# A change to a kernel

A Trainium2 kernel in Tile for eight cores. Each change is traced through the code before it is run; then its result is given, and at the end why.

## The inputs

From the reference program:

~~~python
D_MODEL = 2048
BATCH = 1
SEQ = 256
DEPTH = 1
CHUNK = 64
Q_BLOCK = 128
N_MEM = 256
EPS = 1e-6
ROPE_THETA = 500000.0
FOX_HEADS = 8
FOX_DIM = 128
FOX_W = FOX_HEADS * FOX_DIM
DIFF_HEADS = 4
DIFF_QK_DIM = 64
DIFF_V_DIM = 2 * DIFF_QK_DIM
DIFF_QK_W = DIFF_HEADS * 2 * DIFF_QK_DIM
DIFF_V_W = DIFF_HEADS * DIFF_V_DIM
ROPE_DIM = DIFF_QK_DIM // 4
MEM_HEADS = 4
MEM_DIM = 128
MEM_W = MEM_HEADS * MEM_DIM
D_FF = 5632
IN_SIZES = (FOX_W, FOX_W, FOX_W, FOX_HEADS, DIFF_QK_W, DIFF_QK_W, DIFF_V_W, MEM_W)
D_IN = sum(IN_SIZES)
kernel_name = 'hybrid_gated_fox_diffattn_macaron_block'
_drawn_inputs = setup_float32
def setup_float32(seed: int = 0) -> dict:
    key = jax.random.key(0)
    ks = iter(jax.random.split(key, 48))
    L = DEPTH
    def nrm(shape, fan_in):
        return jax.random.normal(next(ks), shape, jnp.float32) * fan_in ** -0.5
    def gain(n):
        return 1.0 + 0.05 * jax.random.normal(next(ks), (L, n), jnp.float32)
    return {
        'x': jax.random.normal(next(ks), (BATCH, SEQ, D_MODEL), jnp.float32),
        'mem': jax.random.normal(next(ks), (BATCH, N_MEM, D_MODEL), jnp.float32),
        'ffn1_pre_g': gain(D_MODEL),
        'ffn1_w_gate': nrm((L, D_MODEL, D_FF), D_MODEL),
        'ffn1_w_up': nrm((L, D_MODEL, D_FF), D_MODEL),
        'ffn1_w_down': nrm((L, D_FF, D_MODEL), D_FF),
        'ffn1_post_g': gain(D_MODEL),
        'mix_pre_g': gain(D_MODEL),
        'w_in': nrm((L, D_MODEL, D_IN), D_MODEL),
        'fox_f_bias': jax.random.uniform(next(ks), (L, FOX_HEADS), jnp.float32, 1.0, 4.0),
        'diff_lambda_q1': 0.1 * jax.random.normal(next(ks), (L, DIFF_QK_DIM), jnp.float32),
        'diff_lambda_k1': 0.1 * jax.random.normal(next(ks), (L, DIFF_QK_DIM), jnp.float32),
        'diff_lambda_q2': 0.1 * jax.random.normal(next(ks), (L, DIFF_QK_DIM), jnp.float32),
        'diff_lambda_k2': 0.1 * jax.random.normal(next(ks), (L, DIFF_QK_DIM), jnp.float32),
        'diff_head_g': gain(DIFF_V_DIM),
        'mem_norm_g': gain(D_MODEL),
        'w_mem_kv': nrm((L, D_MODEL, 2 * MEM_W), D_MODEL),
        'w_branch_fox': nrm((L, FOX_W, D_MODEL), FOX_W),
        'w_branch_diff': nrm((L, DIFF_V_W, D_MODEL), DIFF_V_W),
        'w_branch_mem': nrm((L, MEM_W, D_MODEL), MEM_W),
        'w_merge_gate': nrm((L, D_MODEL, 3 * D_MODEL), D_MODEL),
        'b_merge_gate': 0.02 * jax.random.normal(next(ks), (L, 3 * D_MODEL), jnp.float32),
        'w_out': nrm((L, D_MODEL, D_MODEL), D_MODEL),
        'mix_post_g': gain(D_MODEL),
        'ffn2_pre_g': gain(D_MODEL),
        'ffn2_w_gate': nrm((L, D_MODEL, D_FF), D_MODEL),
        'ffn2_w_up': nrm((L, D_MODEL, D_FF), D_MODEL),
        'ffn2_w_down': nrm((L, D_FF, D_MODEL), D_FF),
        'ffn2_post_g': gain(D_MODEL),
    }
def setup_float32(seed=0):
    import zlib
    import numpy as np
    out = dict(_drawn_inputs(seed))
    spreads = {}
    factors = {'diff_lambda_q1': 200.0,
     'mem_norm_g': 8.0,
     'b_merge_gate': 8.0,
     'ffn2_post_g': 3.466,
     'diff_lambda_q2': 64.0,
     'diff_lambda_k2': 64.0,
     'diff_head_g': 8.0,
     'fox_f_bias': 3.739}
    for name, (base, spread) in spreads.items():
        noise = np.random.default_rng([zlib.crc32(name.encode()), seed]).standard_normal(out[name].shape)
        drawn = base * np.exp(spread * noise) if base else spread * noise
        out[name] = __import__('jax').numpy.asarray(drawn.astype(out[name].dtype))
    for name, factor in factors.items():
        out[name] = (out[name] * factor).astype(out[name].dtype)
    return out
def setup_inputs():
    return {k: jnp.asarray(v).astype(jnp.bfloat16) for k, v in setup_float32(0).items()}
~~~

## The kernel

This version passes the check below. Parts that the changes do not touch are left out, as marked.

~~~python
import numpy as np
import ml_dtypes
from concourse import mybir
import concourse.bass as bass
BF = mybir.dt.bfloat16
F32 = mybir.dt.float32
AF = mybir.ActivationFunctionType
ALU = mybir.AluOpType
AX = mybir.AxisListType
CORES = ("core_a", "core_b", "hbm")
GROUPS = [list(range(8))]
EPS = 1e-6
NEG = -1e30
P = 128
J = 16
FL = 704
def input_shard_spec():
    col = (None, None, CORES)
    row = (None, CORES, None)
    return {
        "ffn1_w_gate": col,
        "ffn1_w_up": col,
# ... lines 23 to 32 left out
def _tables():
    bf = ml_dtypes.bfloat16
    p = np.arange(P)
    ident = np.eye(P)
    rot = np.zeros((P, P))
    for blk in (0, 64):
        for d in range(8):
            rot[blk + d + 8, blk + d] = -1.0
            rot[blk + d, blk + d + 8] = 1.0
    ones = np.ones((P, P))
    causal = np.where(p[None, :] <= p[:, None], 0.0, NEG)
    sel = (p[:, None] % 16 == np.arange(16)[None, :]).astype(float)
    upper = np.where(p[:, None] <= p[None, :], 1.0, 0.0)
    same_t = (p[:, None] // 8 == p[None, :] // 8) / 2048.0
    cb = np.concatenate([ident, rot, ones, sel, upper, same_t], axis=1).astype(bf)
    pos = np.arange(256, dtype=np.float32)
    inv = (np.float32(500000.0) ** (-np.arange(0, 16, 2, dtype=np.float32) / np.float32(16))).astype(np.float32)
    ang = (pos[:, None] * inv[None, :]).astype(np.float32)
    cos, sin = np.cos(ang).T, np.sin(ang).T
    scal = np.zeros((8, P, 24), np.float32)
    cs = np.zeros((8, P, 2, 256), np.float32)
    um = np.zeros((8, P, 3, P), np.float32)
    for r in range(8):
        cs[r, :, 0] = 1.0
# ... lines 57 to 64 left out
        else:
# ... lines 66 to 71 left out
            scal[r, :, 2] = 1.0
            scal[r, :, 4] = 0.8
            scal[r, :, 5] = -0.5
            um[r, :, 0] = np.where(p[None, :] // 64 <= p[:, None] // 64, 0.0, NEG)
    return dict(
        cb=cb,
        scal=scal.reshape(8 * P, 24),
        cs=cs.reshape(8 * P, 512),
        um=um.reshape(8 * P, 384).astype(bf),
    )
class Interleaver:
    def __init__(self, free_banks):
        self.t = 0.0
        self.events = {}
        self.tasks = []
        self.free_banks = free_banks
    def add(self, gen, prio):
        self.tasks.append([gen, 0.0, None, prio])
    def fire(self, name, delay=0.0):
        self.events[name] = self.t + delay
    def run(self):
        while self.tasks:
            best = None
            for task in self.tasks:
                gen, ready, cond, prio = task
                if cond is not None:
                    if cond[0] == "ev":
                        if cond[1] not in self.events:
                            continue
                        ready = max(ready, self.events[cond[1]])
                    elif len(self.free_banks) < cond[1]:
                        continue
                key = (0, prio) if ready <= self.t else (1, ready)
                if best is None or key < best[0]:
                    best = (key, ready, task)
            assert best is not None, "no task can run"
            _, ready, task = best
            self.t = max(self.t, ready)
            task[2] = None
            try:
                kind, val = next(task[0]); print("IL", round(self.t), task[0].__name__, task[3], kind, val, len(self.free_banks))
            except StopIteration:
                self.tasks.remove(task)
                continue
            if kind == "pe":
                self.t += val
                task[1] = self.t
            elif kind == "wait":
                task[1] = self.t + val
            elif kind == "until":
                task[1] = val
            elif kind == "prio":
                task[3] = val
            else:
                task[1] = self.t
                task[2] = (kind, val)
def kernel(tc, ins, outs):
    engines = {mybir.EngineType.PE, mybir.EngineType.Activation, mybir.EngineType.DVE, mybir.EngineType.SP}
    with tc.sbuf_pool(name="sb", bufs=1) as pool, tc.psum_pool(name="ps", bufs=1) as pp:
        with tc.sbuf_pool(name="wp", bufs=1) as wp:
            with tc.manual_schedule(engines=engines):
                _body(tc, ins, outs, pool, pp, wp)
def _body(tc, ins, outs, pool, pp, wp):
    nc = tc.nc
    out = outs[0]
    tabs = {k: nc.inline_tensor(v, name=f"tab_{k}") for k, v in _tables().items()}
    sp = nc.sync
    gq = nc.gpsimd
    mm = nc.tensor.matmul
    COL = 0.515
    free_banks = list(range(8))
    il = Interleaver(free_banks)
    held = {}
    def bank(shape, name, dt=F32):
        assert free_banks, "no free PSUM bank for " + name
        i = free_banks.pop(0)
        cnt[0] += 1
        t = pp.tile(shape, dt, name=f"{name}_{cnt[0]}", tag=f"b{i}")
        held[id(t)] = (i, t)
        return t
    def free(t):
        free_banks.append(held.pop(id(t))[0])
    cnt = [0]
    def sb(shape, dt, name, tag=None, bufs=None):
        cnt[0] += 1
        n = f"{name}_{cnt[0]}"
        return pool.tile(shape, dt, name=n, tag=tag or n, bufs=bufs)
    def big(name, tag):
        return sb([P, 4096], BF, name, tag=tag)
    def mid(shape, name):
        return sb(shape, BF, name, tag="mid", bufs=3)
    def wt(shape, dt, name, offset):
        cnt[0] += 1
        return wp.tile(shape, dt, name=f"{name}_{cnt[0]}", offset=offset)
    YB = 8 * 4 * FL * 2
    DB = 2 * YB
    table = [None]
    def need(name):
        if table[0] != name:
            nc.scalar.preload_act_table_set(name)
            table[0] = name
    NLE, SILU = "natural_log_exp_and_others", "silu_and_others"
    def act(dst, src, func, **kw):
        if func in (AF.Exp, AF.Ln):
            need(NLE)
        elif func == AF.Silu:
            need(SILU)
        return nc.scalar.activation(dst, src, func, **kw)
    V = nc.vector
    loads = []
    DEPTH = 4
    def load(dst, src, depth=None):
        d = sp.dma_start(out=dst, in_=src)
        loads.append(d)
        if depth and len(loads) > depth:
            tc.add_manual_dep(
                d.ins,
                loads[-1 - depth].ins.name,
                mybir.DependencyInfo(mybir.DependencyClass.Sync, mybir.DependencyReason.DATA),
                reason="short queue ahead of the exchanges",
            )
        return d
    xt = big("x", "bigA")
    xv = xt[:].rearrange("p (h f) -> p h f", h=2)
    xsrc = ins["x"][0].rearrange("(h p) f -> p h f", h=2)
    def load_x(c):
        load(xv[:, :, c * 512 : c * 512 + 512], xsrc[:, :, c * 512 : c * 512 + 512])
# ... lines 199 to 236 left out
    def load_gu(wg, wu, base, order, tiles, depth=None, before=None):
        gv = ins[wg][0].rearrange("(j p) f -> p j f", p=P)
        uv = ins[wu][0].rearrange("(j p) f -> p j f", p=P)
        for c in order:
            if before:
                before(c)
            t = wt([P, 2, 2 * FL], BF, f"{wg}{c}", base + c * 8 * FL)
            for q in (0, 1) if c == 0 and not depth else (slice(0, 2),):
                load(t[:, q, 0:FL], gv[:, 2 * c : 2 * c + 2, :][:, q, :], depth)
                load(t[:, q, FL:], uv[:, 2 * c : 2 * c + 2, :][:, q, :], depth)
            tiles[c] = t
    def load_down(wn, tiles, depth=None):
        for n in range(4):
            t = wt([P, 6, 512], BF, f"{wn}{n}", DB + n * 6144)
            cols = slice(n * 512, n * 512 + 512)
            load(t[64:128, 0, :], ins[wn][0, 0:64, cols], depth)
            wv = ins[wn][0, 64:704, cols].rearrange("(u p) f -> p u f", p=P)
            for u in (0, 2, 4) if depth else (0,):
                n_u = min(2, 5 - u) if depth else 5
                load(t[:, 1 + u : 1 + u + n_u, :], wv[:, u : u + n_u, :], depth)
            tiles[n] = t
    gu1, wd1 = [None] * 8, [None] * 4
    memh = []
    def before_gu1(c):
        if c in (2, 4, 5):
            load_x({2: 1, 4: 2, 5: 3}[c])
        if c == 5:
            for h in range(2):
                t = wt([P, 2048], BF, "mem", YB + 33024 + h * 4096)
                load(t[:], ins["mem"][0, h * 128 : h * 128 + 128, :])
                memh.append(t[:])
# ... lines 268 to 276 left out
    def load_win(slot, n, off):
        for j in range(0, 16, 4):
            load(win[:, j : j + 4, slot * P : slot * P + n], wiv[:, j : j + 4, bass.ds(off, n)], DEPTH)
# ... lines 280 to 321 left out
    free(wps)
    def rstd_into(dst, src):
        act(dst, src, AF.Ln, bias=epst[:])
        act(dst, dst, AF.Exp, scale=-0.5)
    def transpose_step(src, diags, gain, dst, j2, blk):
        ps = bank([P, 2, 256], "tp")
        for q in range(2):
            for h in range(2):
                mm(ps[:, q, h * 128 : h * 128 + 128], lhsT=blk(src[h], j2 * 2 + q), rhs=diags[h][:, 0:P], start=True, stop=True)
        for q in range(2):
            j = j2 * 2 + q
            if q == 0:
                act(dst[:, j, :], ps[:, q, :], AF.Copy, scale=gain[:, j : j + 1])
            else:
                V.tensor_scalar(dst[:, j, :], ps[:, q, :], gain[:, j : j + 1], None, op0=ALU.mult)
        free(ps)
    def gu_lhs(gu, j, m):
        w = gu[j // 2][:, j % 2, :]
        o = 640 if m == 10 else (m % 2) * 768 + (m // 2) * P
        return w[:, o : o + P]
    h1 = big("h1", "bigB")
    h1v = h1[:].rearrange("p (j t) -> p j t", j=J)
# ... lines 344 to 355 left out
    def x_step(j2):
        transpose_step(xs_, idents, g1T, h1v, j2, lambda s, j: s[:, j * P : j * P + P])
        if j2 % 2 == 1:
            c = j2 // 2
            cols = slice(c * 512, c * 512 + 512)
            act(xjk[:, 0:512], xs_[0][:, cols], AF.Square, accum_out=xss[:, 0, c : c + 1])
            V.scalar_tensor_tensor(xjk[:, 1024:1536], xs_[1][:, cols], 1.0, xs_[1][:, cols], op0=ALU.mult, op1=ALU.mult, accum_out=xss[:, 1, c : c + 1])
    def scale_diag(sums, dg):
        xr = sb([P, 2], F32, "xrs")
        V.tensor_reduce(xr[:], sums[:], axis=AX.X, op=ALU.add)
        V.tensor_scalar(xr[:], xr[:], 1.0 / 2048, None, op0=ALU.mult)
        rstd_into(xr[:], xr[:])
        for h in range(2):
            V.tensor_scalar(dg[:, h, :], ident, xr[:, h : h + 1], None, op0=ALU.mult)
    def scale_bcast(dst, dg):
        yield "banks", 1
        rps = bank([P, 2, P], "rbc")
        for h in range(2):
            mm(rps[:, h, :], lhsT=onesf[:], rhs=dg[:, h, :], start=True, stop=True)
        act(dst, rps[:].rearrange("p h t -> p (h t)"), AF.Copy)
        free(rps)
        yield "pe", 500
    def transpose_gains():
        gps = bank([P, 1024], "gps", BF)
        nc.tensor.transpose(gps[:, 0:71], grow[0:71, :], ident[0:71, 0:71])
        V.tensor_copy(gT[:], gps[:, 0:71])
        free(gps)
        V.scalar_tensor_tensor(ag_s[:], hg, scal[:, 4:5], scal[:, 3:4], op0=ALU.mult, op1=ALU.add)
        V.tensor_copy(fbs[:], fb8[:])
# ... lines 385 to 389 left out
    def gate_up(gu, moving, order, ko, ac, sl):
        yield "banks", 3
        bk = [bank([P, 4, P], "gu2") for _ in range(3)]
        def one(m, i):
            mm(
                bk[m // 4][:, m % 4, :],
                lhsT=gu_lhs(gu, order[i], m),
                rhs=moving(order[i]),
                start=(i == 0 and m % 4 == 0),
                stop=(i == J - 1),
                skip_group_check=True,
            )
        for i in range(ko):
            for m in range(11):
                one(m, i)
            yield "pe", 11 * 128 * COL
        need(SILU)
        for b in (2, 0, 1):
            nm = min(4, 11 - 4 * b)
            for m in range(4 * b, 4 * b + nm):
                for i in range(ko, J):
                    one(m, i)
                    if i % 8 == 7:
                        yield "pe", min(8, J - ko) * 128 * COL
            v = bk[b]
            if b == 2:
                act(sl[64:128, 4, :], v[0:64, 0, :], AF.Silu)
                act(sl[0:64, 5, :], v[64:128, 0, :], AF.Silu)
                act(sl[64:128, 5, :], v[0:64, 2, :], AF.Silu)
                V.tensor_tensor(ac[:, 5, :], sl[:, 5, :], v[:, 1, :], op=ALU.mult)
            else:
                k = 2 * b
                act(sl[64:128, k : k + 2, :], v[0:64, 0:4:2, :], AF.Silu)
                act(sl[0:64, k + 1 : k + 3, :], v[64:128, 0:4:2, :], AF.Silu)
                if b == 0:
                    V.tensor_tensor(ac[64:128, 0, :], sl[64:128, 0, :], bk[2][64:128, 2, :], op=ALU.mult)
                    V.tensor_tensor(ac[:, 1, :], sl[:, 1, :], v[:, 1, :], op=ALU.mult)
                else:
                    V.tensor_tensor(ac[:, 2, :], sl[:, 2, :], bk[0][:, 3, :], op=ALU.mult)
                    V.tensor_tensor(ac[:, 3:5, :], sl[:, 3:5, :], v[:, 1:4:2, :], op=ALU.mult)
        for t in bk:
            free(t)
    gbanks = [bank([P, 2, 256], "gu") for _ in range(6)]
    KO = 12
# ... lines 434 to 437 left out
    def gu_mm(j, m, start, stop):
        mm(gbanks[m // 2][:, m % 2, :], lhsT=gu_lhs(gu1, j, m), rhs=h1v[:, j, :], start=start, stop=stop, skip_group_check=True)
    def done(gen):
        for _ in gen:
            pass
# ... lines 443 to 466 left out
    for k in (5, 0, 1, 2, 3, 4):
        nm = 1 if k == 5 else 2
        for m in range(2 * k, 2 * k + nm):
            for j in range(KO, J):
                gu_mm(j, m, False, j == J - 1)
        gu = sb([P, 2, 256], BF, "gus", tag="xg" if k == 5 else ("t1", "t2", "gexp")[k % 3], bufs=1)
        V.tensor_tensor(gu[:, 0:nm, :], gbanks[k][:, 0:nm, :], rbc[:].unsqueeze(1).to_broadcast([P, nm, 256]), op=ALU.mult)
        free(gbanks[k])
# ... lines 475 to 495 left out
    def evac(ps, dst, n):
        o = n * 512
        if n == 3:
            act(dst[:, o : o + 256], ps[:, 0:256], AF.Copy)
            V.tensor_copy(dst[:, o + 256 : o + 512], ps[:, 256:512])
        elif n % 2 == 1:
            act(dst[:, o : o + 512], ps[:], AF.Copy)
        else:
            V.tensor_copy(dst[:, o : o + 512], ps[:])
        free(ps)
    def down(actv, wd, h, arrive=None):
        part = sb([P, 2048], BF, "part", tag="xch", bufs=4)
        recv = sb([P, 2048], BF, "recv", tag="xch", bufs=4)
        for n in range(4):
            if arrive:
                yield "until", arrive(n)
            yield "banks", 1
            ps = bank([P, 512], "dn")
            for k in range(6):
                p0 = 64 if k == 0 else 0
                mm(ps[:], lhsT=actv[p0:, k, :], rhs=wd[n][p0:, k, :], start=(k == 0), stop=(k == 5))
                if k == 2:
                    yield "pe", 3 * 512 * COL
            evac(ps, part, n)
            if n == 3:
                all_to_all(part, recv, h)
            yield "pe", 3 * 512 * COL
        return recv
    def all_to_all(part, recv, h):
        with tc.collective(replica_groups=GROUPS, shared_outs=[recv[:]], sems=1, stream=f"a2a{h}") as cc:
            (r,) = cc.sems
            inc = 0
            for i in range(2):
                cols = slice(i * 1024, i * 1024 + 1024)
                inc += cc.remote_dma_broadcast_einops(
                    recv[:, cols], part[:, cols], remote_sem=r, rearrange="R (S p) f -> S (R p) f", sizes=dict(S=8, p=16)
                )
            cc.wait_inc(r, inc, acquire=[recv[:]])
    def all_gather(dst, src, stream):
        with tc.collective(replica_groups=GROUPS, shared_outs=[dst], sems=1, stream=stream) as cc:
            (r,) = cc.sems
            inc = cc.remote_dma_broadcast_einops(dst, src, remote_sem=r, repeat="R p f -> S p R f")
            cc.wait_inc(r, inc, acquire=[dst])
    A2A_NS, AG_NS = 4800, 4000
    def square_sum(src, name):
        sq = sb([P, 256], BF, name, tag="sq", bufs=2)
        act(sq[:], src, AF.Square)
        yield "wait", 600
        yield "banks", 1
        ps = bank([P, 512], "ms")
        for j in range(J):
            mm(ps[:, 0:16], lhsT=mean2048[:], rhs=sq[:, j * 16 : j * 16 + 16], start=(j == 0), stop=(j == J - 1))
        r = sb([P, 16], F32, "rstd", tag="rstd", bufs=4)
        rstd_into(r[:], ps[:, 0:16])
        free(ps)
        yield "pe", 250
        return r
    def bc_j(r):
        return r[:].unsqueeze(1).to_broadcast([P, 16, 16])
    def bc_t(g):
        return g.unsqueeze(2).to_broadcast([P, 16, 16])
    def jt(ap):
        return ap.rearrange("p (j t) -> p j t", j=16)
    def post_norm(recv, xres, gpost, gpre, factor, name):
        yield "banks", 2
        ps = bank([P, 512], "rs")
        for j in range(J):
            mm(ps[:, j * 16 : j * 16 + 16], lhsT=recv[:, j * P : j * P + P], rhs=sel, start=True, stop=True)
        yield "pe", 250
        y = ps[:, 0:256]
        yg = sb([P, 256], F32, "yg", tag="yg", bufs=1)
        V.scalar_tensor_tensor(jt(yg[:]), jt(y), factor, bc_t(gpost), op0=ALU.mult, op1=ALU.mult)
        r = yield from square_sum(y, "sqa")
        free(ps)
        xn = sb([P, 256], F32, name, tag=name, bufs=1)
        V.tensor_tensor(jt(yg[:]), jt(yg[:]), bc_j(r), op=ALU.mult)
        V.tensor_tensor(xn[:], yg[:], xres, op=ALU.add)
        yield "wait", 1300
        xg = sb([P, 256], F32, "xg", tag="xg", bufs=1)
        V.tensor_tensor(jt(xg[:]), jt(xn[:]), bc_t(gpre), op=ALU.mult)
        r2 = yield from square_sum(xn[:], "sqb")
        hb = sb([P, 256], BF, "hb", tag="hb", bufs=2)
        V.tensor_tensor(jt(hb[:]), jt(xg[:]), bc_j(r2), op=ALU.mult)
        return xn, hb
    hmix = big("hmix", "bigB")
    hmv = hmix[:].rearrange("p (h r j t) -> p h r j t", h=2, r=8, j=16)
    kmem = sb([P, 256], BF, "kmemb")
    vmem = sb([P, 2, P], BF, "vmemb")
    a_s, b_s = scal[:, 2:3], scal[:, 3:4]
    lsc = sb([P, 4], F32, "lsc")
    def memory():
        mT = big("mT", "bigA")
        mTv = mT[:].rearrange("p (j t) -> p j t", j=J)
        for j2 in range(8):
            yield "banks", 1
            ps = bank([P, 2, 256], "tp")
            for q in range(2):
                for h in range(2):
                    blk = memh[h].rearrange("t (p j) -> t j p", j=J)[:, 2 * j2 + q, :]
                    mm(ps[:, q, h * P : h * P + P], lhsT=blk, rhs=ident, start=True, stop=True)
            if j2 % 2 == 0:
                act(mTv[:, 2 * j2 : 2 * j2 + 2, :], ps[:], AF.Copy)
            else:
                V.tensor_copy(mTv[:, 2 * j2 : 2 * j2 + 2, :], ps[:])
            free(ps)
            yield "pe", 4 * 128 * COL
            yield "wait", 200
        yield from scale_bcast(rmem[:], mdg)
        yield "wait", 500
        yield "banks", 1
        kps = bank([P, 512], "kmem")
        for j in range(J):
            mm(kps[:, 0:256], lhsT=wkv[:, j, :], rhs=mTv[:, j, :], start=(j == 0), stop=(j == J - 1))
            if j % 4 == 3:
                yield "pe", 4 * 256 * COL
        mine = sb([P, 256], BF, "kvmine", tag="hb", bufs=2)
        V.tensor_tensor(mine[:], kps[:, 0:256], rmem[:], op=ALU.mult)
        free(kps)
        every = mid([P, 8, 256], "kvall")
        all_gather(every[:], mine[:], "m")
        lw = sb([1, 2, 64], F32, "lw")
        V.tensor_tensor(lw[:], lamv[:, 0:4:2, :], lamv[:, 1:4:2, :], op=ALU.mult)
        ls = sb([1, 2], F32, "ls")
        V.tensor_reduce(ls[:], lw[:], axis=AX.X, op=ALU.add)
        act(ls[:], ls[:], AF.Exp)
        lam1 = sb([1, 1], F32, "lam1")
        V.scalar_tensor_tensor(lam1[:], ls[:, 0:1], 0.2, ls[:, 1:2], op0=ALU.add, op1=ALU.subtract)
        yield "wait", 1500
        yield "banks", 1
        lps = bank([P, 512], "lam")
        mm(lps[:, 0:1], lhsT=onesf[0:1, :], rhs=lam1[:], start=True, stop=True)
        lam = sb([P, 1], F32, "lam")
        V.tensor_scalar(lam[:], lps[:, 0:1], a_s, None, op0=ALU.mult)
        free(lps)
        V.scalar_tensor_tensor(lsc[:, 3:4], lam[:], -1.0, lam[:], op0=ALU.mult, op1=ALU.max)
        V.tensor_scalar(lsc[:, 3:4], lsc[:, 3:4], 1.0, None, op0=ALU.max)
        V.reciprocal(lsc[:, 0:1], lsc[:, 3:4])
        V.scalar_tensor_tensor(lsc[:, 1:2], lam[:], -1.0, lsc[:, 0:1], op0=ALU.mult, op1=ALU.mult)
        V.scalar_tensor_tensor(lsc[:, 2:3], lsc[:, 0:1], EPS, lsc[:, 0:1], op0=ALU.mult, op1=ALU.mult)
        yield "wait", AG_NS
        yield "prio", URGENT
        vpid = V.partition_id()
        head = V.snap(vpid % 4)
        V.tensor_scalar(kmem[:], every[:, bass.ds(head, 1), :].rearrange("p o k -> p (o k)"), a_s, None, op0=ALU.mult)
        vt = sb([P, 256], BF, "vt", tag="vt")
        V.tensor_scalar(vt[:], every[:, bass.ds(head + 4, 1), :].rearrange("p o k -> p (o k)"), a_s, None, op0=ALU.mult)
        yield "wait", 500
        yield "banks", 1
        vps = bank([P, 8, P], "vt", BF)
        for h in range(2):
            nc.tensor.transpose(vps[:, h, :], vt[:, h * P : h * P + P], ident)
        V.tensor_copy(vmem[:], vps[:, 0:2, :])
        free(vps)
        il.fire("mem")
    k0 = sb([P, 256], BF, "k0")
    k1 = sb([P, 256], BF, "k1")
    v0 = sb([P, 2, P], BF, "v0")
    v1 = sb([P, 2, P], BF, "v1")
    lfb = [None, None]
    FS = 128.0**-0.5
    def project(h):
        if h == 1:
            yield "ev", "mem"
        hv = hmv[:, h]
        hc = mid([P, J, P], "hc")
# ... lines 661 to 666 left out
        def qk(ps, m, slot):
            for j in range(J):
                mm(ps[:, m, :], lhsT=win[:, j, slot * P : slot * P + P], rhs=hv[:, :, j, :], start=(j == 0), stop=(j == J - 1))
                if j % 8 == 7:
                    yield "pe", 8 * 128 * COL
        yield from qk(ps0, 0, 0)
        yield from qk(ps0, 1, 2)
# ... lines 674 to 680 left out
        for j in range(J):
            mm(vps[:, 0:264], lhsT=hc[:, j, :], rhs=win[:, j, 4 * P : 6 * P + 8], start=(j == 0), stop=(j == J - 1))
            if j % 4 == 3:
                yield "pe", 4 * 264 * COL
        mm(rps[:, 0:256], lhsT=rotm, rhs=raw[:].rearrange("p a t -> p (a t)"), start=True, stop=True)
        yield "pe", 256 * COL
        z8 = sb([P, 8], F32, "z8", tag="z8", bufs=2)
        V.tensor_tensor(z8[:], vps[:, 256:264], fbs[:], op=ALU.add)
        z = sb([P, 8], F32, "z", tag="z", bufs=2)
        V.scalar_tensor_tensor(z[:, 0:8], z8[:], -1.0, z8[:], op0=ALU.mult, op1=ALU.max)
        act(z[:, 0:8], z[:, 0:8], AF.Exp, scale=-1.0)
        act(z[:, 0:8], z[:, 0:8], AF.Ln, bias=1.0)
# ... lines 693 to 705 left out
        lf = sb([P, 2, P], F32, f"lf{h}")
        for sl in range(2):
            V.tensor_scalar(lf[:, sl, :], onesf[:], zr[:, sl : sl + 1], None, op0=ALU.mult)
        lfb[h] = lf
        yield from qk(ps1, 0, 1)
        yield from qk(ps1, 1, 3)
        q1 = sb([P, P], BF, "q1", tag="q1", bufs=2)
        act(q1[:], ps1[:, 0, :], AF.Copy, scale=FS)
        free(ps0)
        yield "ev", "mem"
        V.scalar_tensor_tensor(k1[:, h * P : h * P + P], ps1[:, 1, :], b_s, kmem[:, h * P : h * P + P], op0=ALU.mult, op1=ALU.add)
        V.scalar_tensor_tensor(v1[:, h, :], vps[:, 128:256], b_s, vmem[:, h, :], op0=ALU.mult, op1=ALU.add)
        free(ps1)
        free(vps)
        if h == 1:
            il.fire("projected")
        yield "wait", 1000
        return q1, qu
    def softmax(ps, nk, nm):
        mx = sb([P, 1], F32, "mx", tag="mx" + nm, bufs=2)
        V.tensor_reduce(mx[:], ps, axis=AX.X, op=ALU.max, negate=True)
        pr = sb([P, 256], BF, "pr", tag="pr" + nm, bufs=2)
        rs = sb([P, 2], F32, "rs", tag="rs" + nm, bufs=2)
        act(pr[:, 0:nk], ps, AF.Exp, bias=mx[:], accum_out=rs[:, 0:1])
        return pr, rs
    def diag(rs, scalar, nm):
        V.reciprocal(rs[:, 1:2], rs[:, 0:1])
        dg = sb([P, P], BF, "dga", tag="dga" + nm, bufs=2)
        if scalar is None:
            V.tensor_scalar(dg[:], ident, rs[:, 1:2], None, op0=ALU.mult)
        else:
            V.tensor_scalar(dg[:], ident, rs[:, 1:2], scalar, op0=ALU.mult, op1=ALU.mult)
        return dg
    def attend(h, q1, qu):
        y = sb([P, 2, P], BF, "y", tag="ymine", bufs=2)
        nk = P * (h + 1)
        kw = dict(skip_group_check=True)
        def forget(ps, slot):
            if h == 1:
                mm(ps[:, 0:P], lhsT=lfb[0][:, slot, :], rhs=upper, start=False, stop=False, **kw)
                mm(ps[:, P:256], lhsT=lfb[0][:, slot, :], rhs=onesf[:], start=False, stop=False, **kw)
            mm(ps[:, nk - P : nk], lhsT=lfb[h][:, slot, :], rhs=upper, start=False, stop=True, **kw)
        yield "banks", 2
        ups = bank([P, 2, 256], "ul")
        for m in range(2):
            mm(ups[:, m, 0:nk], lhsT=qu[:, m, :], rhs=k0[:, 0:nk], start=(m == 0), stop=False, **kw)
            mm(ups[:, m, nk - P : nk], lhsT=ident, rhs=umt[:, 0, :], start=False, stop=(m == 1), **kw)
        forget(ups[:, 0, :], 0)
        fps = bank([P, 512], "fl")
        if h == 0:
            mm(fps[:, 0:P], lhsT=q1[:], rhs=k1[:, 0:P], start=True, stop=False, **kw)
            mm(fps[:, P:256], lhsT=q1[:], rhs=kmem[:, P:256], start=False, stop=False, **kw)
            mm(fps[:, 0:256], lhsT=ident, rhs=umt[:, 1:3, :].rearrange("p a t -> p (a t)"), start=False, stop=False, **kw)
        else:
            mm(fps[:, 0:256], lhsT=q1[:], rhs=k1[:], start=True, stop=False, **kw)
            mm(fps[:, P:256], lhsT=ident, rhs=umt[:, 1, :], start=False, stop=False, **kw)
        forget(fps, 1)
        yield "pe", 1024 * COL + 900
        u0, r0 = softmax(ups[:, 0, 0:nk], nk, "u0")
        u1, r1 = softmax(ups[:, 1, 0:nk], nk, "u1")
        fp, rf = softmax(fps[:, 0:256], 256, "f")
        d0 = diag(r0, lsc[:, 0:1], "u0")
        d1 = diag(r1, lsc[:, 1:2], "u1")
        df = diag(rf, None, "f")
        free(ups)
        free(fps)
        yield "wait", 2400
        yield "banks", 2
        pt = bank([P, 2, P], "pt")
        for b in range(h + 1):
            mm(pt[:, b, :], lhsT=u0[:, b * P : b * P + P], rhs=d0[:], start=True, stop=False)
            mm(pt[:, b, :], lhsT=u1[:, b * P : b * P + P], rhs=d1[:], start=False, stop=True)
        pu = sb([P, 2, P], BF, "pu", tag="pu", bufs=2)
        V.tensor_copy(pu[:, 0 : h + 1, :], pt[:, 0 : h + 1, :])
        free(pt)
        ptf = bank([P, 2, P], "ptf")
        for b in range(2):
            mm(ptf[:, b, :], lhsT=fp[:, b * P : b * P + P], rhs=df[:], start=True, stop=True)
        pf = sb([P, 2, P], BF, "pf", tag="pf", bufs=2)
        act(pf[:], ptf[:], AF.Copy)
        free(ptf)
        yield "pe", 6 * 128 * COL
        yield "wait", 600
        yield "banks", 2
        yps = bank([P, P], "y")
        for b in range(h + 1):
            mm(yps[:], lhsT=v0[:, b, :], rhs=pu[:, b, :], start=(b == 0), stop=(b == h))
        yfps = bank([P, P], "yf")
        for b in range(2):
            vv = vmem[:, 1, :] if (h == 0 and b == 1) else v1[:, b, :]
            mm(yfps[:], lhsT=vv, rhs=pf[:, b, :], start=(b == 0), stop=(b == 1))
        yield "pe", 4 * 128 * COL
        sq = sb([P, P], BF, "squ", tag="squ", bufs=2)
        act(sq[:], yps[:], AF.Square)
        V.tensor_copy(y[:, 1, :], yfps[:])
        free(yfps)
        yield "prio", URGENT - 1
        yield "wait", 400
        yield "banks", 1
        msp = bank([P, 512], "msu")
        mm(msp[:, 0:P], lhsT=mean128[:], rhs=sq[:], start=True, stop=True)
        rr = sb([P, P], F32, "rr", tag="rr", bufs=1)
        act(rr[:], msp[:, 0:P], AF.Ln, bias=lsc[:, 2:3])
        act(rr[:], rr[:], AF.Exp, scale=scal[:, 5:6])
        free(msp)
        V.scalar_tensor_tensor(y[:, 0, :], yps[:], ag_s[:], rr[:], op0=ALU.mult, op1=ALU.mult)
        free(yps)
        yall = mid([P, 8, 256], "yall")
        all_gather(yall[:], y[:].rearrange("p a t -> p (a t)"), f"ag{h}")
        yield "prio", URGENT + h
        yield "wait", 1500 + AG_NS
        return yall
    gate_out = [[None, None], [None, None]]
    def gates(h):
        hv = hmv[:, h]
        yield "ev", f"hmix{h}"
        for m in range(2):
            yield "banks", 2
            ps = bank([P, 3, P], "gt")
            for i in range(3):
                for j in range(J):
                    mm(ps[:, i, :], lhsT=wgate[i][:, j, m * P : m * P + P], rhs=hv[:, :, j, :], start=(j == 0), stop=(j == J - 1))
                    if j % 8 == 7:
                        yield "pe", 8 * 128 * COL
            e = sb([P, 3, P], F32, "gexp", tag="gexp", bufs=1)
            for i in range(3):
                V.tensor_scalar(e[:, i, :], ps[:, i, :], bmT[:, 2 * i + m : 2 * i + m + 1], -43.0, op0=ALU.add, op1=ALU.max)
            free(ps)
            act(e[:], e[:], AF.Exp, scale=-1.0)
            act(e[:], e[:], AF.Ln, bias=1.0)
            g = sb([P, 3, P], BF, "gate", tag="gate", bufs=4)
            act(g[:], e[:], AF.Exp, scale=-1.0)
            gate_out[h][m] = g
            il.fire(f"gates{h}{m}")
    def merge(h, yall):
        mg = sb([P, 2, P], BF, "mg", tag="mg", bufs=2)
        br = []
        for m in range(2):
            yield "banks", 2
            ps = bank([P, 3, P], "br")
            for i, (f, n) in enumerate([(0, 8), (8, 4), (12, 4)]):
                for k in range(n):
                    r, sl = (k // 2, k % 2) if i == 0 else (4 + k, i - 1)
                    mm(ps[:, i, :], lhsT=wbr[:, f + k, m * P : m * P + P], rhs=yall[:, r, sl * P : sl * P + P], start=(k == 0), stop=(k == n - 1))
                yield "pe", n * 128 * COL
            br.append(ps)
        for m in range(2):
            yield "ev", f"gates{h}{m}"
            pr = sb([P, 3, P], F32, "mprod", tag="gexp", bufs=1)
            V.tensor_tensor(pr[:], br[m][:], gate_out[h][m][:], op=ALU.mult)
            free(br[m])
            V.tensor_tensor(pr[:, 0, :], pr[:, 0, :], pr[:, 1, :], op=ALU.add)
            V.tensor_tensor(mg[:, m, :], pr[:, 0, :], pr[:, 2, :], op=ALU.add)
        yield "wait", 1500
        if h == 1:
            yield "ev", "sent1"
        part = sb([P, 2048], BF, "pmix", tag="xch", bufs=4)
        recv = sb([P, 2048], BF, "rmix", tag="xch", bufs=4)
        for n in range(4):
            yield "banks", 1
            ps = bank([P, 512], "wo")
            for m in range(2):
                mm(ps[:], lhsT=mg[:, m, :], rhs=wo[:, m, n * 512 : n * 512 + 512], start=(m == 0), stop=(m == 1))
            evac(ps, part, n)
            if n == 3:
                all_to_all(part, recv, h)
            yield "pe", 1024 * COL
        return recv
    gfin = wt([P, 256], F32, "gfin", 43520)
    URGENT, BULK = 0, 10
    def half(h):
        yield "prio", BULK + h
        yield "wait", 1300
        rc = yield from down(act1[:, :, h * P : h * P + P], wd1, h)
        yield "prio", URGENT + h
        yield "wait", A2A_NS
        x1, hb = yield from post_norm(rc, xT[:, h * 256 : h * 256 + 256], gcol["ffn1_post_g"], gcol["mix_pre_g"], 0.5, f"x1{h}")
        all_gather(hmix[:, h * 2048 : h * 2048 + 2048].rearrange("p (r f) -> p r f", r=8), hb[:], f"ag{h}")
        il.fire(f"hmix{h}", 1000 + AG_NS)
        yield "wait", 1000 + AG_NS
        yield "prio", URGENT + 4 + h
        q = yield from project(h)
        yield "prio", URGENT + h
        yall = yield from attend(h, *q)
        rc = yield from merge(h, yall)
        yield "wait", A2A_NS
        x2, hb = yield from post_norm(rc, x1[:], gcol["mix_post_g"], gcol["ffn2_pre_g"], 1.0, f"x2{h}")
        if h == 0:
            h2s.append(big("h2", "bigA"))
        h2 = h2s[0]
        all_gather(h2[:, h * 2048 : h * 2048 + 2048].rearrange("p (r f) -> p r f", r=8), hb[:], f"ag{h}")
        if h == 0:
            il.fire("sent1")
        xs = sb([P, 2, 16, 8], F32, "xs", tag="xs", bufs=1)
        act(xs[:], x2[:].rearrange("p (c b t) -> p b t c", c=8, b=2), AF.Copy)
        if h == 0:
            V.tensor_scalar(gfin[:], gfin_b[:], 0.5, None, op0=ALU.mult)
            nc.gpsimd.memset(selc[:], 0.0)
            for c in range(8):
                nc.gpsimd.tensor_copy(selc[:, c, :].rearrange("p (t k) -> p t k", k=8)[:, :, c], sel)
        yield "wait", 1000
        yield "banks", 1
        ps = bank([P, 2, P], "xr")
        for b in range(2):
            nc.tensor.transpose(ps[:, b, :], xs[:, b].rearrange("p t c -> p (t c)"), identf)
        xr = sb([P, 256], F32, "xr", tag=f"x1{h}", bufs=1)
        act(xr[:], ps[:].rearrange("p b d -> p (b d)"), AF.Copy)
        free(ps)
        yield "pe", 430
        yield "wait", AG_NS
        yield "prio", BULK + h
        hv = h2[:].rearrange("p (h r j t) -> p h r j t", h=2, r=8, j=16)[:, h]
        order = [2 * c + q for c in range(7, -1, -1) for q in range(2)]
        yield from gate_up(gu2, lambda j: hv[:, :, j, :], order, 12 if h == 0 else 0, act2[:, h], sil[:, h])
        need(NLE)
        yield "wait", 900
        rc = yield from down(act2[:, h], wd2, h)
        yield "prio", URGENT + 2 + h
        yield "wait", A2A_NS
        yield "banks", 2
        ps = bank([P, 512], "fin")
        for c in range(8):
            mm(ps[:, 0:256], lhsT=selc[:, c, :], rhs=rc[:, c * 256 : c * 256 + 256], start=(c == 0), stop=(c == 7))
        yield "pe", 2048 * COL
        jk = sb([P, 256], BF, "jk2", tag="sq", bufs=2)
        ss = sb([P, 1], F32, "ssf", tag="ssf", bufs=2)
        act(jk[:], ps[:, 0:256], AF.Square, accum_out=ss[:])
        yg = sb([P, 256], F32, "ygf", tag="yg", bufs=1)
        V.tensor_tensor(yg[:], ps[:, 0:256], gfin[:], op=ALU.mult)
        free(ps)
        yield "wait", 700
        sps = bank([P, 512], "sst")
        mm(sps[:, 0:1], lhsT=same_t, rhs=ss[:], start=True, stop=True)
        yield "pe", 300
        r = sb([P, 1], F32, "rf", tag="rf", bufs=2)
        rstd_into(r[:], sps[:, 0:1])
        free(sps)
        ob = sb([P, 256], BF, "ob", tag="hb", bufs=2)
        V.scalar_tensor_tensor(ob[:], yg[:], r[:], xr[:], op0=ALU.mult, op1=ALU.add)
        fin = mid([P, 8, 256], "finall")
        all_gather(fin[:], ob[:], f"ag{h}")
        sp.dma_start(
            out=out[0, h * 128 : h * 128 + 128, :].rearrange("(r t) (c d) -> (t c) r d", r=8, c=8),
            in_=fin[:],
        )
    def ffn2_loads():
        yield "ev", "mem"
        load_gu("ffn2_w_gate", "ffn2_w_up", YB, range(7, 5, -1), gu2, 3)
        yield "ev", "projected"
        load_gu("ffn2_w_gate", "ffn2_w_up", YB, range(5, -1, -1), gu2, 3)
        load_down("ffn2_w_down", wd2, DEPTH)
    h2s = []
    act2 = sb([P, 2, 6, P], BF, "act2", tag="acts")
    il.add(ffn2_loads(), -1)
    il.add(half(0), 0)
    il.add(half(1), 1)
    il.add(memory(), BULK + 0.5)
    il.add(gates(0), BULK + 2)
    il.add(gates(1), BULK + 3)
    il.run()
~~~

## The check

Each version is built for the chip and then run in the instruction-level simulator with its race detector on. The run must end, and the outputs must be finite and agree with the reference within bounds. A version can fail by a data race, a semaphore race, a deadlock, NaN or inf, wrong values, a read of memory that it has not written, or a refusal by the build. The simulator fills memory that was never written with NaN and refuses most reads of bytes that still belong to an earlier tile. Tile gives a tile its slot at its first write; tiles of one tag take their slots in the order in which the code first writes them, while other ready work may be reordered; a deadlock over slots is found when the kernel is built.

## Change 1, to the kernel above

~~~diff
--- before.py
+++ after.py
@@ -85,11 +85,19 @@
         self.events = {}
         self.tasks = []
         self.free_banks = free_banks
+        self.clock = {"act": 0.0, "dve": 0.0}
+        self.chain = 0.0
+    def op(self, engine, ns):
+        end = max(self.clock[engine], self.chain) + ns
+        self.clock[engine] = end
+        self.chain = end + 130.0
     def add(self, gen, prio):
         self.tasks.append([gen, 0.0, None, prio])
     def fire(self, name, delay=0.0):
-        self.events[name] = self.t + delay
+        self.events[name] = max(self.t, self.chain) + delay
     def run(self):
+        for e in self.clock:
+            self.clock[e] = 0.0
         while self.tasks:
             best = None
             for task in self.tasks:
@@ -107,6 +115,7 @@
             assert best is not None, "no task can run"
             _, ready, task = best
             self.t = max(self.t, ready)
+            self.chain = self.t + 100.0
             task[2] = None
             try:
                 kind, val = next(task[0]); print("IL", round(self.t), task[0].__name__, task[3], kind, val, len(self.free_banks))
@@ -116,6 +125,8 @@
             if kind == "pe":
                 self.t += val
                 task[1] = self.t
+            elif kind == "sync":
+                task[1] = self.chain + val
             elif kind == "wait":
                 task[1] = self.t + val
             elif kind == "until":
@@ -125,6 +136,20 @@
             else:
                 task[1] = self.t
                 task[2] = (kind, val)
+def _cols(*aps):
+    sizes = [int(np.prod(a.shape[1:])) for a in aps if hasattr(a, "shape")]
+    return max(sizes, default=0)
+class Counted:
+    def __init__(self, engine, il):
+        self.engine, self.il = engine, il
+    def __getattr__(self, name):
+        call = getattr(self.engine, name)
+        def counted(*args, **kw):
+            n = _cols(*args)
+            if n:
+                self.il.op("dve", 70.0 + 1.04 * n)
+            return call(*args, **kw)
+        return counted
 def kernel(tc, ins, outs):
     engines = {mybir.EngineType.PE, mybir.EngineType.Activation, mybir.EngineType.DVE, mybir.EngineType.SP}
     with tc.sbuf_pool(name="sb", bufs=1) as pool, tc.psum_pool(name="ps", bufs=1) as pp:
@@ -169,6 +194,7 @@
     def need(name):
         if table[0] != name:
             nc.scalar.preload_act_table_set(name)
+            il.op("act", 1280.0)
             table[0] = name
     NLE, SILU = "natural_log_exp_and_others", "silu_and_others"
     def act(dst, src, func, **kw):
@@ -176,8 +202,9 @@
             need(NLE)
         elif func == AF.Silu:
             need(SILU)
+        il.op("act", 90.0 + 0.85 * _cols(src))
         return nc.scalar.activation(dst, src, func, **kw)
-    V = nc.vector
+    V = Counted(nc.vector, il)
     loads = []
     DEPTH = 4
     def load(dst, src, depth=None):
@@ -536,11 +563,11 @@
             (r,) = cc.sems
             inc = cc.remote_dma_broadcast_einops(dst, src, remote_sem=r, repeat="R p f -> S p R f")
             cc.wait_inc(r, inc, acquire=[dst])
-    A2A_NS, AG_NS = 4800, 4000
+    A2A_NS, AG_NS = 4000, 4000
     def square_sum(src, name):
         sq = sb([P, 256], BF, name, tag="sq", bufs=2)
         act(sq[:], src, AF.Square)
-        yield "wait", 600
+        yield "sync", 100
         yield "banks", 1
         ps = bank([P, 512], "ms")
         for j in range(J):
@@ -570,7 +597,7 @@
         xn = sb([P, 256], F32, name, tag=name, bufs=1)
         V.tensor_tensor(jt(yg[:]), jt(yg[:]), bc_j(r), op=ALU.mult)
         V.tensor_tensor(xn[:], yg[:], xres, op=ALU.add)
-        yield "wait", 1300
+        yield "sync", 0
         xg = sb([P, 256], F32, "xg", tag="xg", bufs=1)
         V.tensor_tensor(jt(xg[:]), jt(xn[:]), bc_t(gpre), op=ALU.mult)
         r2 = yield from square_sum(xn[:], "sqb")
@@ -599,9 +626,8 @@
                 V.tensor_copy(mTv[:, 2 * j2 : 2 * j2 + 2, :], ps[:])
             free(ps)
             yield "pe", 4 * 128 * COL
-            yield "wait", 200
         yield from scale_bcast(rmem[:], mdg)
-        yield "wait", 500
+        yield "sync", 0
         yield "banks", 1
         kps = bank([P, 512], "kmem")
         for j in range(J):
@@ -620,7 +646,7 @@
         act(ls[:], ls[:], AF.Exp)
         lam1 = sb([1, 1], F32, "lam1")
         V.scalar_tensor_tensor(lam1[:], ls[:, 0:1], 0.2, ls[:, 1:2], op0=ALU.add, op1=ALU.subtract)
-        yield "wait", 1500
+        yield "sync", 100
         yield "banks", 1
         lps = bank([P, 512], "lam")
         mm(lps[:, 0:1], lhsT=onesf[0:1, :], rhs=lam1[:], start=True, stop=True)
@@ -632,14 +658,14 @@
         V.reciprocal(lsc[:, 0:1], lsc[:, 3:4])
         V.scalar_tensor_tensor(lsc[:, 1:2], lam[:], -1.0, lsc[:, 0:1], op0=ALU.mult, op1=ALU.mult)
         V.scalar_tensor_tensor(lsc[:, 2:3], lsc[:, 0:1], EPS, lsc[:, 0:1], op0=ALU.mult, op1=ALU.mult)
-        yield "wait", AG_NS
         yield "prio", URGENT
+        yield "sync", AG_NS - 1000
         vpid = V.partition_id()
         head = V.snap(vpid % 4)
         V.tensor_scalar(kmem[:], every[:, bass.ds(head, 1), :].rearrange("p o k -> p (o k)"), a_s, None, op0=ALU.mult)
         vt = sb([P, 256], BF, "vt", tag="vt")
         V.tensor_scalar(vt[:], every[:, bass.ds(head + 4, 1), :].rearrange("p o k -> p (o k)"), a_s, None, op0=ALU.mult)
-        yield "wait", 500
+        yield "sync", 100
         yield "banks", 1
         vps = bank([P, 8, P], "vt", BF)
         for h in range(2):
@@ -719,7 +745,7 @@
         free(vps)
         if h == 1:
             il.fire("projected")
-        yield "wait", 1000
+        yield "sync", 0
         return q1, qu
     def softmax(ps, nk, nm):
         mx = sb([P, 1], F32, "mx", tag="mx" + nm, bufs=2)
@@ -760,7 +786,8 @@
             mm(fps[:, 0:256], lhsT=q1[:], rhs=k1[:], start=True, stop=False, **kw)
             mm(fps[:, P:256], lhsT=ident, rhs=umt[:, 1, :], start=False, stop=False, **kw)
         forget(fps, 1)
-        yield "pe", 1024 * COL + 900
+        yield "pe", 1024 * COL
+        yield "wait", 100
         u0, r0 = softmax(ups[:, 0, 0:nk], nk, "u0")
         u1, r1 = softmax(ups[:, 1, 0:nk], nk, "u1")
         fp, rf = softmax(fps[:, 0:256], 256, "f")
@@ -769,7 +796,7 @@
         df = diag(rf, None, "f")
         free(ups)
         free(fps)
-        yield "wait", 2400
+        yield "sync", 0
         yield "banks", 2
         pt = bank([P, 2, P], "pt")
         for b in range(h + 1):
@@ -784,8 +811,7 @@
         pf = sb([P, 2, P], BF, "pf", tag="pf", bufs=2)
         act(pf[:], ptf[:], AF.Copy)
         free(ptf)
-        yield "pe", 6 * 128 * COL
-        yield "wait", 600
+        yield "sync", 0
         yield "banks", 2
         yps = bank([P, P], "y")
         for b in range(h + 1):
@@ -800,7 +826,7 @@
         V.tensor_copy(y[:, 1, :], yfps[:])
         free(yfps)
         yield "prio", URGENT - 1
-        yield "wait", 400
+        yield "sync", 0
         yield "banks", 1
         msp = bank([P, 512], "msu")
         mm(msp[:, 0:P], lhsT=mean128[:], rhs=sq[:], start=True, stop=True)
@@ -813,7 +839,7 @@
         yall = mid([P, 8, 256], "yall")
         all_gather(yall[:], y[:].rearrange("p a t -> p (a t)"), f"ag{h}")
         yield "prio", URGENT + h
-        yield "wait", 1500 + AG_NS
+        yield "sync", AG_NS
         return yall
     gate_out = [[None, None], [None, None]]
     def gates(h):
@@ -827,14 +853,17 @@
                     mm(ps[:, i, :], lhsT=wgate[i][:, j, m * P : m * P + P], rhs=hv[:, :, j, :], start=(j == 0), stop=(j == J - 1))
                     if j % 8 == 7:
                         yield "pe", 8 * 128 * COL
-            e = sb([P, 3, P], F32, "gexp", tag="gexp", bufs=1)
+            e = ps
             for i in range(3):
                 V.tensor_scalar(e[:, i, :], ps[:, i, :], bmT[:, 2 * i + m : 2 * i + m + 1], -43.0, op0=ALU.add, op1=ALU.max)
-            free(ps)
+            yield "sync", 0
             act(e[:], e[:], AF.Exp, scale=-1.0)
+            yield "sync", 0
             act(e[:], e[:], AF.Ln, bias=1.0)
+            yield "sync", 0
             g = sb([P, 3, P], BF, "gate", tag="gate", bufs=4)
             act(g[:], e[:], AF.Exp, scale=-1.0)
+            free(ps)
             gate_out[h][m] = g
             il.fire(f"gates{h}{m}")
     def merge(h, yall):
@@ -856,9 +885,8 @@
             free(br[m])
             V.tensor_tensor(pr[:, 0, :], pr[:, 0, :], pr[:, 1, :], op=ALU.add)
             V.tensor_tensor(mg[:, m, :], pr[:, 0, :], pr[:, 2, :], op=ALU.add)
-        yield "wait", 1500
-        if h == 1:
-            yield "ev", "sent1"
+            yield "sync", 0
+        yield "sync", 0
         part = sb([P, 2048], BF, "pmix", tag="xch", bufs=4)
         recv = sb([P, 2048], BF, "rmix", tag="xch", bufs=4)
         for n in range(4):
@@ -878,17 +906,17 @@
         yield "wait", 1300
         rc = yield from down(act1[:, :, h * P : h * P + P], wd1, h)
         yield "prio", URGENT + h
-        yield "wait", A2A_NS
+        yield "sync", A2A_NS
         x1, hb = yield from post_norm(rc, xT[:, h * 256 : h * 256 + 256], gcol["ffn1_post_g"], gcol["mix_pre_g"], 0.5, f"x1{h}")
         all_gather(hmix[:, h * 2048 : h * 2048 + 2048].rearrange("p (r f) -> p r f", r=8), hb[:], f"ag{h}")
-        il.fire(f"hmix{h}", 1000 + AG_NS)
-        yield "wait", 1000 + AG_NS
+        il.fire(f"hmix{h}", AG_NS)
+        yield "sync", AG_NS
         yield "prio", URGENT + 4 + h
         q = yield from project(h)
         yield "prio", URGENT + h
         yall = yield from attend(h, *q)
         rc = yield from merge(h, yall)
-        yield "wait", A2A_NS
+        yield "sync", A2A_NS
         x2, hb = yield from post_norm(rc, x1[:], gcol["mix_post_g"], gcol["ffn2_pre_g"], 1.0, f"x2{h}")
         if h == 0:
             h2s.append(big("h2", "bigA"))
@@ -903,7 +931,7 @@
             nc.gpsimd.memset(selc[:], 0.0)
             for c in range(8):
                 nc.gpsimd.tensor_copy(selc[:, c, :].rearrange("p (t k) -> p t k", k=8)[:, :, c], sel)
-        yield "wait", 1000
+        yield "sync", 100
         yield "banks", 1
         ps = bank([P, 2, P], "xr")
         for b in range(2):
@@ -917,11 +945,11 @@
         hv = h2[:].rearrange("p (h r j t) -> p h r j t", h=2, r=8, j=16)[:, h]
         order = [2 * c + q for c in range(7, -1, -1) for q in range(2)]
         yield from gate_up(gu2, lambda j: hv[:, :, j, :], order, 12 if h == 0 else 0, act2[:, h], sil[:, h])
+        yield "sync", 0
         need(NLE)
-        yield "wait", 900
         rc = yield from down(act2[:, h], wd2, h)
         yield "prio", URGENT + 2 + h
-        yield "wait", A2A_NS
+        yield "sync", A2A_NS
         yield "banks", 2
         ps = bank([P, 512], "fin")
         for c in range(8):
@@ -933,7 +961,7 @@
         yg = sb([P, 256], F32, "ygf", tag="yg", bufs=1)
         V.tensor_tensor(yg[:], ps[:, 0:256], gfin[:], op=ALU.mult)
         free(ps)
-        yield "wait", 700
+        yield "sync", 0
         sps = bank([P, 512], "sst")
         mm(sps[:, 0:1], lhsT=same_t, rhs=ss[:], start=True, stop=True)
         yield "pe", 300
~~~

### Trace

1. Hunks in order.
- `Interleaver`: adds `clock`, `chain`, `op`; `fire` uses `max(self.t, self.chain)`; `run` zeroes the clocks and sets `chain` to `t + 100` on each resume; new kind `"sync"`.
- `_cols` and `Counted`: a wrapper around `nc.vector`. `need` and `act` call `il.op`; `V = Counted(nc.vector, il)`.
- `A2A_NS` goes from 4800 to 4000.
- `square_sum`, `post_norm`, `memory`, `project`, `attend`, `half`: fixed waits become `"sync"` or go away. Tags crossed by these yields include `sq`, `yg`, `xg`, `mid`, `vt`, `xs`.
- `gates`: `e` is now the PSUM tile `ps` (bank tag `b{i}`), with `free(ps)` moved after the last activation and three `"sync"` yields added. Tag `gexp` loses one user.
- `merge`: a `"sync"` per `m`; the wait on `"sent1"` is gone. Tags `gexp`, `mg`, `xch`.

2. Does the wrapper run as plain Python? `__getattr__` is reached only for names not set in `__init__`, so `engine` and `il` resolve normally. `V.partition_id()` has no positional arguments, so `_cols()` gives `max([], default=0) = 0` and no `op`. `V.snap(vpid % 4)` passes one value, counted only if it has `shape`. For `V.tensor_tensor(jt(yg[:]), jt(y-like), ...)` the shape is [128,16,16], so n = 256 and the op costs 70 + 266 = 336. `None` and floats are filtered by `hasattr`. The call is forwarded with unchanged arguments, and `il` exists before `need`, `act` and `V`. Uses of `V` in left-out lines cannot be examined.

3. Can `"sync"` stall the interleaver? It sets `task[1] = self.chain + val` and leaves `task[2]` at `None`, so such a task is always eligible. `op` before `run` can inflate `chain`, but each resume executes `self.chain = self.t + 100.0`. After a `"prio"` yield the chain is reset, so `yield "prio", ...` then `yield "sync", A2A_NS` resumes at about t + 4100. That changes only emission order. Data order still comes from Tile's tracked dependencies, so an early timer cannot expose unarrived bytes: `cc.wait_inc(r, inc, acquire=[recv[:]])` orders the readers.

4. What emission order can break is a tag whose older tile still has a reader emitted later. On in-order DVE the newer tile's first write would then wait for a reader queued behind it. The candidates are tiles living across yields with `bufs=1`, among them `yg`, `xg`, `xs`.

5. `gates` in PSUM. `V.tensor_scalar(e[:, i, :], ps[:, i, :], ...)` for i = 0, 1, 2 reads and writes columns 128i to 128i+127 of one F32 bank (384 × 4 = 1536 bytes, under 2048). All three groups of 16 matmuls are emitted before it, so no `start` follows in that bank. F32 writes by VectorE and ScalarE into PSUM are legal: the Trainium skill's PSUM page limits such writes to 4-byte dtypes. Each instruction has one tensor input from PSUM; `bmT` is a pointer scalar. Exp and Ln work in place on identical addresses. The DVE-to-ACT handover is a tracked dependency on the same tile. `free(ps)` follows `act(g[:], e[:], ...)`, so no later owner of the bank is emitted before that read. Values: the clamp at -43 gives at most exp(43), about 5e18, finite in F32. Arithmetic is as before.

6. Banks held longer: can all tasks block? `gates` holds one bank only across `"pe"` and `"sync"`, both of which resume. `merge` can hold two `br` banks waiting for `gates{h}{m}`; two merges hold 4 and the gates in progress hold up to 2, leaving 2 for `yield "banks", 2`. `project(0)` waiting on `"mem"` holds `ps1`, `vps` by the printed tail; `memory` needs 1. `project(1)` waits for `"mem"` before taking any. `sps = bank(...)` has no guard, yet there the other half holds at most 3 (`gate_up`) or 1 or 2. The cycle does not form. Bank requests in the hidden part of `project` stay unexamined.

7. Is `gexp` safe with the new `"sync"` inside merge's m loop? `pr` is written, summed and read into `mg[:, m, :]` before that yield. No live `pr` crosses it, and `e` no longer uses the tag.

8. First pair of `post_norm` calls. `half(0)` finishes `down` at D. `half(1)` then needs 4 × 3072 × 0.515 = 6.3 µs of PE time, so its exchange ends at least 6.3 µs later. `post_norm` in the model: 250, then chain 100 + 466 + 438 + 100 = 1104 to the matmuls, 250, then 100 + 932 to the second sync, 100 + 466 + 438 + 100, 250: about 4 µs in all. `yg` lives about 2.4 µs and `xg` about 1.9 µs. Delays by bulk chunks are at most 0.8 µs each, and half 0 has the better priority. No overlap on these tags.

9. Second pair, where `yield "ev", "sent1"` is gone. Could half 1 reach `xg`, `yg`, or `h2s[0]` before half 0? `project(1)` starts with `yield "ev", "mem"`, while `project(0)` waits for the same event near its end. If `project(0)` is already waiting there, half 1 still has four `qk` groups (4 × 16 × 128 × 0.515 = 4.2 µs) and the 16 × 264 product (2.2 µs) after `"mem"`, while half 0 needs no further projection. In that case `attend(1)` begins 6 µs or more after `attend(0)`. If gates bind instead, `gates(1)` (priority 13) has 6.3 µs of PE work mostly after `gates(0)` (12). The offset exceeds the 4 µs of a `post_norm`; half 0's x2 part and `h2s.append` come first. This is an estimate, since part of `project` is left out.

10. `xch` with 4 buffers after that removal. First writes: `part`/`recv` of down 0, of down 1, then `pmix`/`rmix` 0, then 1. Before `pmix` 1, both down pairs are dead, because their `recv` is read in the x1 `post_norm`. Live are at most pmix0, rmix0, pmix1, rmix1: exactly 4. The FFN2 `part` of half 0 comes after its x2 `post_norm` has read rmix0. The exchange uses stream `a2a1` and the h2 gather uses `ag0`, each with its own `cc.sems`; `"sent1"` was a Python emission event, not a chip semaphore, so no hardware wait left with it. All cores emit the same order.

11. Other tags. `mid` (3): kvall is dead at `"mem"`, hc0 after its V product, so hc1, yall0, yall1 fit. `hb` (2): each tile is gathered directly after its write, without a yield. `sq` (2): at most two live. `xs` (1): written, then transposed about 0.7 µs of model time later, against a 6 µs offset. FFN2's `ygf` appears after 11 µs of `gate_up` plus `down`, past both x2 norms. `need(NLE)` after the sync is safe, since `act` rechecks `table[0]` for every Exp, Ln and Silu.

12. Weighing. No certain fault was found. The riskiest new access is half 1's second `post_norm` writing single-buffered `xg`/`yg`, and reading `h2s[0]`, without `"sent1"`; half 1's later `down`, with its 6.3 µs of PE time, likely keeps it behind half 0. The remaining risk is a slot deadlock should the modelled times bring the halves together. The forecast is a pass.

Verdict before the run: it passes the check (chance of passing: 75 in 100).

### Result

The version passed the check.

## Why change 1 passed

A near version deadlocked:

~~~text
concourse.bass_interp.DeadlockException: Deadlock detected!
Tile gexp_203_1344 (needed by I-1345, InstTensorScalarPtr from kernel.py::151) is waiting for a slot of tag 'gexp' of pool 'sb' (bufs=1); all of that tag's slots are held by gexp_201_1291.
If the tiles on a line above must be live at the same time, raise bufs= for their tag or give some of them another tag.
Core 0, ins I-1346, InstTensorScalarPtr from kernel.py::151 deadlocked waiting for instruction I-1345, InstTensorScalarPtr from kernel.py::151 to start in instruction I-1346
[cut]
~~~

From that version to this one:

~~~diff
--- before.py
+++ after.py
@@ -854,8 +854,7 @@
                     if j % 8 == 7:
                         yield "pe", 8 * 128 * COL
-            e = sb([P, 3, P], F32, "gexp", tag="gexp", bufs=1)
+            e = ps
             for i in range(3):
                 V.tensor_scalar(e[:, i, :], ps[:, i, :], bmT[:, 2 * i + m : 2 * i + m + 1], -43.0, op0=ALU.add, op1=ALU.max)
-            free(ps)
             yield "sync", 0
             act(e[:], e[:], AF.Exp, scale=-1.0)
@@ -865,4 +864,5 @@
             g = sb([P, 3, P], BF, "gate", tag="gate", bufs=4)
             act(g[:], e[:], AF.Exp, scale=-1.0)
+            free(ps)
             gate_out[h][m] = g
             il.fire(f"gates{h}{m}")
~~~

The place most likely to break was `gates`, where three `yield "sync", 0` now stand between the `V.tensor_scalar` writes of `e` and the last read `act(g[:], e[:], AF.Exp, scale=-1.0)`. In the near version `e` was `sb([P, 3, P], F32, "gexp", tag="gexp", bufs=1)`. At any of those yields the interleaver may resume the other `gates` task, or `merge`, whose `pr` shares the tag. A second `gexp` tile is then written first on the vector engine while the first tile's later activations are not yet emitted.

The message shows this pattern: `gexp_203_1344`, needed by an `InstTensorScalarPtr`, waits for the only slot, held by `gexp_201_1291`. Both name stems, `gexp_201` and `gexp_203`, are from `gates`, since merge's tile is called `mprod`. That the holder's release sits behind the blocked write is likely; the message is cut.

Here `e = ps` removes that allocation, and each live `e` sits in its own bank tag `b{i}`. `free(ps)` comes after the last activation, so `free_banks` cannot hand the bank out before that read is emitted. The remaining printed user of `gexp` inside the interleaved part, merge's `pr`, is written and read to the end with no yield between. The deciding rule, one slot per `bufs=1` tag until its tile is released, comes from the message.

On a chip. No chip run of this version is shown, and a pass in the simulator leaves that open.

The trace in hindsight. Steps 5 and 7 decided it: the bank is freed after the last read, and `gexp` loses the user that would cross a yield. Neither step said that the new yields would have broken the old SBUF tile.

Step 6's "`project(1)` waits for `"mem"` before taking any" is correct: the wait is the first statement of `project` when `h == 1`. Step 8's "6.3 µs" recounts as 4 × 3072 × 0.515 = 6328 ns, correct.

Steps 6 and 9 rested on left-out lines of `project` and on modelled times; the pass settles for this build that the halves do not collide on `xg` or `yg`, and that no bank request starves.

To carry over. When yields are inserted between a tile's first write and its last read in interleaved emission, check that no other task can first-write a tile of the same single-slot tag, or take the same bank, in the gap.
